# A change to a kernel

A Trainium2 kernel in Tile. Each change is traced through the code before it is run; then its result is given, and at the end why.

## The inputs

From the reference program:

~~~python
D_MODEL = 2048
BATCH = 1
SEQ = 256
DEPTH = 1
HEAD_DIM = 128
ATTN_WIDTH = D_MODEL // 2
ATTN_HEADS = ATTN_WIDTH // HEAD_DIM
CONV_WIDTH = D_MODEL - ATTN_WIDTH
CONV_GROUPS = CONV_WIDTH // HEAD_DIM
MIX_WIDTH = ATTN_WIDTH + CONV_WIDTH
IN_WIDTH = 3 * ATTN_WIDTH + 2 * CONV_WIDTH
DILATED_PATTERNS = ((128, 1), (512, 4), (2048, 16))
CONV_KERNEL = 31
D_FF = 5632
ROPE_THETA = 10000.0
NORM_EPS = 1e-6
N_MOD = 9
MASK_VALUE = -1e30
kernel_name = "hybrid_dilated_attn_conformer_conv_macaron"
_first_inputs = setup_inputs
_narrow_inputs = setup_inputs
~~~

The reference program's inputs, by name, type and shape:

~~~text
x: float32 [1, 256, 2048]
c: float32 [1, 2048]
w_ada: float32 [1, 2048, 18432]
b_ada: float32 [1, 18432]
ffn1_pre_g: float32 [1, 2048]
ffn1_w_gate: float32 [1, 2048, 5632]
ffn1_w_up: float32 [1, 2048, 5632]
ffn1_w_down: float32 [1, 5632, 2048]
ffn1_post_g: float32 [1, 2048]
mix_pre_g: float32 [1, 2048]
w_in: float32 [1, 2048, 5120]
conv_w: float32 [1, 31, 1024]
conv_b: float32 [1, 1024]
conv_ln_g: float32 [1, 1024]
conv_ln_b: float32 [1, 1024]
attn_out_g: float32 [1, 1024]
conv_out_g: float32 [1, 1024]
w_out: float32 [1, 2048, 2048]
mix_post_g: float32 [1, 2048]
ffn2_pre_g: float32 [1, 2048]
ffn2_w_gate: float32 [1, 2048, 5632]
ffn2_w_up: float32 [1, 2048, 5632]
ffn2_w_down: float32 [1, 5632, 2048]
ffn2_post_g: float32 [1, 2048]
~~~

## The kernel

This version passes the check below.

~~~python
from contextlib import ExitStack
import numpy as np
import concourse.bass as bass
import concourse.tile as tile
from concourse import mybir
from concourse._compat import with_exitstack
F32 = mybir.dt.float32
F32R = mybir.dt.float32r
AF = mybir.ActivationFunctionType
ALU = mybir.AluOpType
AX = mybir.AxisListType
PSUM = bass.MemoryType.PSUM
P = 128
D = 2048
S = 256
NT = S // P
F = 5632
NK = D // P
BLK = 512
HD = 128
HEADS = 8
HB = 4
AW = 1024
CW = 1024
NCT = CW // P
TAPS = 31
PAD = TAPS // 2
EPS = 1e-6
CH = 2
MW = 1024
JF = 4
TAIL1 = 7
TAIL_AT1 = (("hh2", "hl2"), ("hh3", "hl3"), ("gs", "ac"))
HEAD1 = 8
HEAD_AT1 = (("ah0", "al0"), ("ah1", "al1"), ("ah2", "al2"), ("ah3", "al3"))
HEAD_AT2 = TAIL_AT2 = (("ah0", "ah1"), ("ah2", "ah3"), ("al2", "al3"), ("ah5", "al5"))
CRATE = 1.8
LRATE = 0.72
MRATE = 0.8
RD = 2
AD = 2
UD = 1
RAW = 7
HILO = 4
SLOT = -(-4 * (S + 2 * PAD) // 64) * 64
STAGES1 = ((0, 4), (4, 8), (8, 12), (12, 16))
STAGES2 = ((0, 4), (4, 10), (10, 16))
@with_exitstack
def encoder_layer(ctx, tc, a, consts, out):
    nc = tc.nc
    keep = ctx.enter_context(tc.tile_pool(name="keep", bufs=1))
    wpool = ctx.enter_context(tc.tile_pool(name="wpool", bufs=HILO))
    mpool = ctx.enter_context(tc.tile_pool(name="mpool", bufs=2))
    work = ctx.enter_context(tc.tile_pool(name="work", bufs=1))
    psum = ctx.enter_context(tc.tile_pool(name="psum", bufs=3 * NT, space=PSUM))
    tpsum = ctx.enter_context(tc.tile_pool(name="tpsum", bufs=2, space=PSUM))
    dram = ctx.enter_context(tc.tile_pool(name="dram", bufs=1, space=bass.MemoryType.DRAM))
    def f32(t):
        return t.bitcast(F32)
    def tr_ps(name):
        return tpsum.tile([P, 512], F32, tag="tr", name=name)
    def mm_ps(name):
        return [psum.tile([P, BLK], F32, tag="mm", name=f"{name}_t{t}") for t in range(NT)]
    def small(name, n, dt=F32):
        return work.tile([P, n], dt, tag="small", bufs=12, name=name)
    def junk(name):
        return work.tile([P, BLK], F32, tag="junk", name=name)
    lanes = []
    def lane(gen, rate):
        entry = [gen, rate, 0.0]
        lanes.append(entry)
        return entry
    def step(entry):
        try:
            next(entry[0])
        except StopIteration:
            lanes.remove(entry)
    later = []
    def defer(chunks, fn):
        later.append([chunks, fn])
    def tick():
        for entry in list(later):
            entry[0] -= 1
            if entry[0] <= 0:
                later.remove(entry)
                entry[1]()
        for entry in list(lanes):
            entry[2] += entry[1]
            while entry[2] >= 1.0 and entry in lanes:
                entry[2] -= 1.0
                step(entry)
    def drain(entry):
        while entry in lanes:
            step(entry)
    def drain_all():
        for entry in list(lanes):
            drain(entry)
    ident = keep.tile([P, P], F32, name="ident")
    crow = work.tile([NK, P], F32, tag="rows", name="crow")
    nc.scalar.dma_start(crow, a["c"].rearrange("o (j p) -> (o j) p", p=P))
    nc.scalar.dma_start(ident, consts["ident"])
    ones = keep.tile([P, P], F32, name="ones")
    nc.vector.memset(ones, 1.0)
    mhalf = keep.tile([P, 1], F32, name="mhalf")
    nc.vector.memset(mhalf, -0.5)
    cact = keep.tile([P, NK], F32, name="cact")
    ps = tr_ps("ps_c")
    nc.tensor.transpose(ps[:, :NK], crow, ident[:NK, :NK])
    nc.scalar.activation(cact, ps[:, :NK], AF.Silu)
    pcols = {}
    def load_cols(names, i):
        rows = work.tile([P, P], F32, tag="rows", name=f"rows{i}")
        at = 0
        for name in names:
            n = a[name].shape[1] // P
            nc.gpsimd.dma_start(rows[at:at + n, :], a[name].rearrange("o (j p) -> (o j) p", p=P))
            pcols[name] = (at, n, i)
            at += n
        prm = keep.tile([P, sum(a[n].shape[1] for n in names) // P], F32, name=f"prm{i}")
        ps = tr_ps(f"ps_prm{i}")
        nc.tensor.transpose(ps[:, :at], rows[:at, :], ident[:at, :at])
        nc.scalar.copy(prm[:, :at], ps[:, :at])
        pcols[i] = prm
    def pcol(name, j=None):
        o, n, i = pcols[name]
        prm = pcols[i]
        return prm[:, o:o + n] if j is None else prm[:, o + j:o + j + 1]
    x = keep.tile([P, NT, D], F32, name="x")
    w_ada = a["w_ada"]
    b_ada = a["b_ada"]
    def mod_sum(vs, c0, n):
        both = mpool.tile([P, MW], F32, tag="acc", name=f"acc{vs[0]}_{c0}")
        nc.gpsimd.memset(both, 0.0)
        accs = []
        for m, v in enumerate(vs):
            n0 = v * D + c0
            acc = both[:, m * n:(m + 1) * n]
            nc.gpsimd.dma_start(acc[0:1, :], b_ada[0:1, n0:n0 + n])
            accs.append(acc)
        kt = CH * BLK // n
        for j0 in range(0, NK, kt):
            ws = []
            for v in vs:
                n0 = v * D + c0
                raw = wpool.tile([P, CH, BLK], F32, tag="raw", bufs=RAW, name=f"ada{v}_{c0}_{j0}")
                w = raw.rearrange("p a b -> p (a b)").rearrange("p (j n) -> p j n", n=n)
                nc.sync.dma_start(w, w_ada[j0 * P:(j0 + kt) * P, n0:n0 + n].rearrange(
                    "(j p) n -> p j n", p=P))
                ws.append(w)
            for j in range(kt):
                for w, acc in zip(ws, accs):
                    tc.keep_in_program_order(nc.vector.scalar_tensor_tensor(
                        acc, w[:, j, :], cact[:, j0 + j:j0 + j + 1], acc,
                        op0=ALU.mult, op1=ALU.add))
            for v in vs:
                yield
        return accs
    def mod_cols(vs, dsts, c0, n):
        accs = yield from mod_sum(vs, c0, n)
        for v, dst, acc in zip(vs, dsts, accs):
            for m in range(0, n, BLK):
                nj = min(BLK, n - m) // P
                ps = tr_ps(f"psc{v}_{c0 + m}")
                for j in range(nj):
                    nc.tensor.transpose(ps[:, j * P:(j + 1) * P], acc[:, m + j * P:m + (j + 1) * P],
                                        ident)
                jk = junk(f"jc{v}_{c0 + m}")
                for j in range(nj):
                    d = (c0 + m) // P + j
                    nc.scalar.activation(jk[:, :P], ps[:, j * P:(j + 1) * P], AF.Copy,
                                         accum_out=dst[:, d:d + 1])
    def affine_tiles(i):
        return (keep.tile([P, NK], F32, name=f"A{i}"), keep.tile([P, NK], F32, name=f"B{i}"))
    def mod_affine(vsh, vsc, gname, A, B, c0, n):
        if 2 * n <= MW:
            yield from mod_cols((vsc, vsh), (A, B), c0, n)
        else:
            yield from mod_cols((vsc,), (A,), c0, n)
            yield from mod_cols((vsh,), (B,), c0, n)
        j0, j1 = c0 // P, (c0 + n) // P
        nc.vector.scalar_tensor_tensor(A[:, j0:j1], A[:, j0:j1], 1.0, pcol(gname)[:, j0:j1],
                                       op0=ALU.add, op1=ALU.mult)
    def mod_gate(v, gname, factor, gc):
        for c0 in range(0, D, MW):
            yield from mod_cols((v,), (gc,), c0, MW)
        nc.vector.scalar_tensor_tensor(gc, gc, factor, pcol(gname), op0=ALU.mult, op1=ALU.mult)
    def gate_tile(gc, i):
        G = [slot(f"a{p}4", [P, NT, BLK], f"G{i}{p}") for p in "hl"]
        ps = tr_ps(f"psg{i}")
        nc.tensor.transpose(ps[:NK, :P], gc, ident)
        rows = work.tile([P, P], F32, tag="rows", name=f"grow{i}")
        nc.scalar.copy(rows[:NK, :], ps[:NK, :P])
        line = dram.tile([1, D], F32, name=f"gline{i}")
        nc.gpsimd.dma_start(line.rearrange("o (j p) -> (o j) p", p=P), rows[:NK, :])
        for m, g in enumerate(G):
            nc.gpsimd.dma_start(g.rearrange("p a b -> p (a b)"),
                                line[0:1, m * MW:(m + 1) * MW].to_broadcast([P, MW]))
        return G
    def slot(tag, shape, name, dt=F32):
        n = int(np.prod(shape[1:]))
        t = work.tile([P, SLOT if tag in ("ah5", "al5") else 4 * S], dt, tag=tag, name=name)[:, :n]
        if len(shape) == 3:
            t = t.rearrange("p (a b) -> p a b", b=shape[2])
        elif len(shape) == 4:
            t = t.rearrange("p (a b c) -> p a b c", b=shape[2], c=shape[3])
        return t
    class Parts:
        def __init__(self, base, tag, slots):
            self.base, self.tag, self.hi, self.lo = base, tag, [], []
            for i in slots:
                self.add(i)
        def add(self, i):
            self.put(len(self.hi), f"{self.tag}h{i}", f"{self.tag}l{i}")
        def put(self, n, hi, lo):
            for parts, tag, p in ((self.hi, hi, "h"), (self.lo, lo, "l")):
                parts.extend([None] * (n + 1 - len(parts)))
                parts[n] = slot(tag, [P, 4, S], f"{self.base}{p}{n}", F32R)
        def h(self, k, n=1):
            return self.hi[k // 4][:, k % 4:k % 4 + n, :]
        def l(self, k, n=1):
            return self.lo[k // 4][:, k % 4:k % 4 + n, :]
    def wchunk(w, r0, kt, cols, name, at=None):
        raw = wpool.tile([P, CH, BLK], F32, tag="raw", bufs=RAW, name=f"raw_{name}")
        if at is None:
            hi = wpool.tile([P, CH, BLK], F32R, tag="hi", name=f"hi_{name}")
            lo = wpool.tile([P, CH, BLK], F32R, tag="lo", name=f"lo_{name}")
        else:
            hi = slot(at[0], [P, CH, BLK], f"hi_{name}", F32R)
            lo = slot(at[1], [P, CH, BLK], f"lo_{name}", F32R)
        r, h, l = raw[:, :kt, :], hi[:, :kt, :], lo[:, :kt, :]
        n = BLK // len(cols)
        for m, n0 in enumerate(cols):
            nc.sync.dma_start(r[:, :, m * n:(m + 1) * n],
                              w[r0:r0 + kt * P, n0:n0 + n].rearrange("(j p) n -> p j n", p=P))
        nc.scalar.copy(h, r)
        nc.vector.tensor_tensor(l, r, f32(h), op=ALU.subtract)
        return h, l
    class Group:
        def __init__(self, ps, xT, w, k0, nk, n0, name, first=True, last=True, kx=0):
            self.ps, self.xT, self.w, self.k0, self.nk, self.name = ps, xT, w, k0, nk, name
            self.cols = n0 if isinstance(n0, tuple) else (n0,)
            self.first, self.last, self.kx = first, last, kx
            self.chunks = -(-nk // CH)
        def load(self, c, at=None):
            kt = min(CH, self.nk - c * CH)
            return wchunk(self.w, (self.k0 + c * CH) * P, kt, self.cols, f"{self.name}_{c}", at)
        def products(self, c, t, hl):
            ts = slice(t * P, (t + 1) * P)
            o = self.ps[t]
            for j in range(min(CH, self.nk - c * CH)):
                k = c * CH + j
                xh = self.xT.h(self.kx + k)[:, 0, ts]
                xl = self.xT.l(self.kx + k)[:, 0, ts]
                h, l = hl[0][:, j, :], hl[1][:, j, :]
                nc.tensor.matmul(o, xh, h, start=self.first and k == 0, stop=False)
                nc.tensor.matmul(o, xh, l, start=False, stop=False)
                nc.tensor.matmul(o, xl, h, start=False, stop=self.last and k == self.nk - 1)
    def load_all(work, places=()):
        return [g.load(c, places[n] if n < len(places) else None) for n, (g, c) in enumerate(work)]
    def in_step(work, places=(), hls=None):
        if hls is None:
            hls = load_all(work, places)
        for t in range(NT):
            for (g, c), hl in zip(work, hls):
                g.products(c, t, hl)
        for _ in work:
            tick()
    def group(*args, tail=0, places=(), **kw):
        g = Group(*args, **kw)
        for c in range(g.chunks - tail):
            in_step([(g, c)])
        if tail:
            in_step([(g, c) for c in range(g.chunks - tail, g.chunks)], places)
    def square_sum(src, dst, name):
        nc.scalar.activation(junk(name)[:, :src.shape[-1]], src, AF.Square, accum_out=dst)
    def rstd_parts(ssp, n, name, act=False, keep_in=None):
        k = ssp.shape[-1]
        ms = small(f"s_{name}", 1)
        r = work.tile([P, 1], F32, tag=keep_in, bufs=NT, name=name) if keep_in else small(name, 1)
        if act:
            nc.scalar.activation(junk(f"j_{name}")[:, :k], ssp, AF.Copy, scale=1.0 / n, bias=EPS / k,
                                 accum_out=ms)
        else:
            nc.vector.tensor_reduce(ms, ssp, axis=AX.X, op=ALU.add)
            nc.vector.tensor_scalar(ms, ms, 1.0 / n, EPS, op0=ALU.mult, op1=ALU.add)
        nc.gpsimd.tensor_tensor(r, ms, mhalf, op=ALU.pow)
        return r
    def split_to(dst, k, n, src, ts=slice(0, S)):
        hi, lo = dst.h(k, n)[:, :, ts], dst.l(k, n)[:, :, ts]
        nc.scalar.copy(hi, src)
        nc.vector.tensor_tensor(lo, src, f32(hi), op=ALU.subtract)
    def pre_norm(hT, rs, A, B, j0, j1, i, t0=0, t1=NT):
        n = (t1 - t0) * P
        for j in range(j0, j1, 2):
            ps = tr_ps(f"pst{i}_{j}_{t0}")
            for t in range(t0, t1):
                xn = work.tile([P, 2 * P], F32, tag="xn", bufs=3, name=f"xn{i}_{j}_{t}")
                nc.vector.tensor_scalar(xn, x[:, t, j * P:(j + 2) * P], rs[t], None, op0=ALU.mult)
                for jj in range(2):
                    o = jj * S + (t - t0) * P
                    nc.tensor.transpose(ps[:, o:o + P], xn[:, jj * P:(jj + 1) * P], ident)
            hf = work.tile([P, 2, S], F32, tag="hf", bufs=2, name=f"hf{i}_{j}_{t0}")
            h = hf[:, :, :n]
            for jj in range(2):
                o = ps[:, jj * S:jj * S + n]
                nc.scalar.activation(h[:, jj, :], o, AF.Identity,
                                     bias=B[:, j + jj:j + jj + 1], scale=A[:, j + jj:j + jj + 1])
            split_to(hT, j, 2, h, slice(t0 * P, t1 * P))
    def transposed(src, ps, n=2):
        for jj in range(n):
            for t in range(NT):
                nc.tensor.transpose(ps[:, jj * S + t * P:jj * S + (t + 1) * P],
                                    src[:, t, jj * P:(jj + 1) * P], ident)
        return ps.rearrange("p (j s) -> p j s", s=S)
    def post_block(f, ssp, G, t, db):
        square_sum(f[db][:, t, :], ssp[:, t * 4 + db:t * 4 + db + 1], "jp")
        nc.vector.tensor_tensor(f[db][:, t, :], f[db][:, t, :], G[db // 2][:, db % 2, :],
                                op=ALU.mult)
    def f_tiles(i, tags=("fs0", "fs1", "fs2", "fs3")):
        return [slot(tag, [P, NT, BLK], f"f{i}_{db}") for db, tag in enumerate(tags)]
    def post_rstd(ssp, i, t):
        return rstd_parts(ssp[:, t * 4:(t + 1) * 4], D, f"pr{i}_{t}")
    def post_add(f, r, i, t):
        sx = small(f"sx{i}_{t}", 4)
        for db in range(4):
            xs = x[:, t, db * BLK:(db + 1) * BLK]
            nc.vector.scalar_tensor_tensor(xs, f[db][:, t, :], r, xs, op0=ALU.mult, op1=ALU.add)
            square_sum(xs, sx[:, db:db + 1], "jx")
        return rstd_parts(sx, D, f"r{i}_{t}", keep_in="rx")
    def next_norm(hT, f, ssp, A, B, j1, i, evict):
        evict(0)
        rs = [post_add(f, post_rstd(ssp, i, 0), i, 0)]
        pre_norm(hT, rs, A, B, 0, JF, i, 0, 1)
        evict(1)
        rs.append(post_add(f, post_rstd(ssp, i, 1), i, 1))
        pre_norm(hT, rs, A, B, JF, j1, i, 0, 1)
        pre_norm(hT, rs, A, B, 0, j1, i, 1, 2)
        return rs
    def act_out(aT, i, gs, pu, name):
        k0 = 4 * len(aT.hi)
        ac = work.tile([P, NT, BLK], F32, tag="ac", name=f"ac{name}")
        for t in range(NT):
            nc.vector.tensor_tensor(ac[:, t, :], pu[t], gs[:, t, :], op=ALU.mult)
        def turn(q):
            src = transposed(ac[:, :, q * 256:(q + 1) * 256], tr_ps(f"pa{name}_{q}"))
            split_to(aT, k0 + 2 * q, 2, src)
        aT.add(i)
        defer(AD, lambda: turn(0))
        defer(AD + 1, lambda: turn(1))
    def gs_tile(name):
        return work.tile([P, NT, BLK], F32, tag="gs", name=f"gs{name}")
    def ffn_up(aT, slot_i, hT, wg, wu, b, i):
        pg = mm_ps(f"pg{i}_{b}")
        group(pg, hT, wg, 0, NK, b * BLK, f"g{i}_{b}")
        gs = gs_tile(f"{i}_{b}")
        for t in range(NT):
            nc.scalar.activation(gs[:, t, :], pg[t], AF.Silu)
        pu = mm_ps(f"pu{i}_{b}")
        group(pu, hT, wu, 0, NK, b * BLK, f"u{i}_{b}")
        act_out(aT, slot_i, gs, pu, f"{i}_{b}")
    def ffn_down(f, aT, wd, ba, bb, th, G, ssp, i):
        for db in range(4):
            pd = mm_ps(f"pd{i}_{th}_{db}")
            group(pd, aT, wd, ba * 4, (bb - ba) * 4, db * BLK, f"d{i}_{th}_{db}",
                  tail=TAIL1 if th == 1 and db == 3 else 0, places=TAIL_AT1)
            def evict(t, db=db, pd=pd):
                if th == 0:
                    nc.scalar.copy(f[db][:, t, :], pd[t])
                else:
                    nc.vector.tensor_tensor(f[db][:, t, :], pd[t], f[db][:, t, :], op=ALU.add)
                    post_block(f, ssp, G, t, db)
            if th == 1 and db == 3:
                return evict
            for t in range(NT):
                evict(t)
    ROUNDS = ((0, 6, (0, 1, 2, 3, 4, 5)), (6, 11, (0, 1, 2, 3, 5)))
    def ffn_start(hT, wg, wu, i, stages, mods_of, norm_of, last_lane, begin=None):
        nb = ROUNDS[0][1]
        aT = Parts(f"a{i}_0", "a", ())
        sums = {}
        for b in range(nb):
            for n, w in enumerate("gu"):
                sums[w, b] = slot(f"a{'hl'[n]}{b}" if b < 4 else f"fs{2 * (b - 4) + n}",
                                  [P, NT, BLK], f"sum{w}{i}_{b}")
        def open_group(w, b, s, ka, kb, ps, first=True, last=True):
            wt = wg if w == "g" else wu
            return Group(ps, hT, wt, ka, kb - ka, b * BLK, f"{w}{i}_{b}_{s}_{ka}", kx=ka,
                         first=first, last=last)
        def run(g):
            for c in range(g.chunks):
                in_step([(g, c)])
        order = [(w, b) for b in range(nb) for w in "gu"]
        for s, (k0, k1) in enumerate(stages):
            begun, ahead = {}, 0
            if s == 0 and begin:
                begun, ahead = begin(open_group, run, order)
            nxt = None
            if s + 1 < len(stages):
                nxt = lane(mods_of(s + 1), 4 * (stages[s + 1][1] - k1) / (nb * (k1 - k0) - 2 - ahead))
            else:
                lane(*last_lane)
            for w, b in order:
                if nxt is not None and (w, b) == order[-1]:
                    drain(nxt)
                    norm_of(s + 1)
                ps, ka = begun.get((w, b), (None, k0))
                if ps is None:
                    ps = mm_ps(f"p{w}{i}_{b}_{s}")
                if ka < k1:
                    run(open_group(w, b, s, ka, k1, ps, first=ka == k0))
                dst = sums[w, b]
                for t in range(NT):
                    if s == 0:
                        nc.scalar.copy(dst[:, t, :], ps[t])
                    else:
                        nc.vector.tensor_tensor(dst[:, t, :], ps[t], dst[:, t, :], op=ALU.add)
                if s + 1 == len(stages):
                    if w == "g":
                        gs = gs_tile(f"{i}_{b}")
                        for t in range(NT):
                            nc.scalar.activation(gs[:, t, :], dst[:, t, :], AF.Silu)
                    else:
                        act_out(aT, ROUNDS[0][2][b], gs, [dst[:, t, :] for t in range(NT)], f"{i}_{b}")
        return aT
    def ffn_rest(hT, aT, wg, wu, wd, gate, i):
        for th, (ba, bb, slots) in enumerate(ROUNDS):
            if th > 0:
                aT = Parts(f"a{i}_{th}", "a", ())
                for b in range(ba, bb):
                    ffn_up(aT, slots[b - ba], hT, wg, wu, b, i)
            else:
                f = f_tiles(i)
                ssp = small(f"ssp{i}", 8)
            G = gate() if th == 1 else None
            evict = ffn_down(f, aT, wd, ba, bb, th, G, ssp, i)
        return f, ssp, evict
    A1, B1 = affine_tiles(1)
    A2, B2 = affine_tiles(2)
    A3, B3 = affine_tiles(3)
    def stage_mods(vsh, vsc, gname, A, B, k0, k1):
        while k0 < k1:
            n = min(BLK // P, k1 - k0)
            yield from mod_affine(vsh, vsc, gname, A, B, k0 * P, n * P)
            k0 += n
    def ffn1_mods(s):
        return stage_mods(0, 1, "ffn1_pre_g", A1, B1, *STAGES1[s])
    def ffn2_mods(s):
        return stage_mods(6, 7, "ffn2_pre_g", A3, B3, *STAGES2[s])
    sx = [small(f"sx0_{t}", 4) for t in range(NT)]
    first = ffn1_mods(0)
    for n in range(4 * STAGES1[0][1]):
        next(first)
        if n % 2 == 1 and n < 8:
            db = n // 2
            for t in range(NT):
                xs = x[:, t, db * BLK:(db + 1) * BLK]
                nc.sync.dma_start(xs, a["x"][t * P:(t + 1) * P, db * BLK:(db + 1) * BLK])
                square_sum(xs, sx[t][:, db:db + 1], "jx")
        if n == 0:
            load_cols(("ffn1_pre_g", "mix_pre_g", "ffn2_pre_g", "ffn1_post_g", "mix_post_g",
                       "ffn2_post_g"), 0)
    rs = [rstd_parts(sx[t], D, f"r0_{t}", act=True, keep_in="rx") for t in range(NT)]
    for _ in first:
        pass
    nc.vector.memset(work.tile([P, 16], F32, name="gap"), 0.0)
    hT = Parts("h1", "h", range(4))
    pre_norm(hT, rs, A1, B1, *STAGES1[0], "1_0")
    def begin2(open_group, run, order):
        in_step(ahead2, hls=hls2 + load_all(ahead2[4:]))
        return {k: (g.ps, STAGES2[0][1]) for k, g in heads2.items()}, len(ahead2)
    load_cols(("conv_b", "conv_ln_g", "conv_ln_b", "attn_out_g", "conv_out_g"), 1)
    g1, g2, g3 = [keep.tile([P, NK], F32, name=f"gc{i}") for i in (1, 2, 3)]
    def later_mods():
        yield from mod_gate(2, "ffn1_post_g", 0.5, g1)
        for c0 in range(0, D, MW):
            yield from mod_affine(3, 4, "mix_pre_g", A2, B2, c0, MW)
        yield from mod_gate(5, "mix_post_g", 1.0, g2)
    aT = ffn_start(hT, a["ffn1_w_gate"], a["ffn1_w_up"], 1, STAGES1, ffn1_mods,
                   lambda s: pre_norm(hT, rs, A1, B1, *STAGES1[s], f"1_{s}"),
                   (later_mods(), LRATE))
    f, ssp, evict = ffn_rest(hT, aT, a["ffn1_w_gate"], a["ffn1_w_up"], a["ffn1_w_down"],
                             lambda: gate_tile(g1, 1), 1)
    drain_all()
    QC = BLK // 2
    hT = Parts("h2", "h", range(4))
    ps_c0 = mm_ps("pc0")
    c0 = Group(ps_c0, hT, a["w_in"], 0, NK, (3 * AW, 3 * AW + CW), "c0")
    ahead = [(c0, c) for c in range(HEAD1)]
    hls = load_all(ahead[:4], HEAD_AT1)
    rs = next_norm(hT, f, ssp, A2, B2, NK, 2, evict)
    in_step(ahead, hls=hls + load_all(ahead[4:]))
    w_in = a["w_in"]
    cos = work.tile([P, NT, HD // 2], F32, name="cos")
    sin = work.tile([P, NT, 2, HD // 2], F32, name="sin")
    lnc = work.tile([P, NT, S], F32, name="lnc")
    nc.sync.dma_start(cos, consts["cos"].rearrange("(t p) h -> p t h", p=P))
    nc.sync.dma_start(sin, consts["sin"].rearrange("(t p) (r h) -> p t r h", p=P, r=2))
    nc.sync.dma_start(lnc, consts["lnc"].rearrange("(t p) k -> p t k", p=P))
    cw = work.tile([P, NCT, TAPS], F32, name="cw")
    cwr = work.tile([TAPS, CW], F32, tag="gs", name="cwr")
    nc.sync.dma_start(cwr, a["conv_w"])
    for ct in range(NCT):
        ps = tr_ps(f"pcw{ct}")
        nc.tensor.transpose(ps[:, :TAPS], cwr[:, ct * P:(ct + 1) * P], ident[:TAPS, :TAPS])
        nc.scalar.copy(cw[:, ct, :], ps[:, :TAPS])
    UW = S + 2 * PAD
    uT = [slot(f"a{p}5", [P, 4, UW], f"uT{p}") for p in "hl"]
    co = [slot(f"ah{i}", [P, 4, S], f"co{i}") for i in range(2)]
    attn = [slot(f"ah{2 + i}", [P, NT, BLK], f"attn{i}") for i in range(2)]
    for u in uT:
        nc.gpsimd.memset(u[:, :, :PAD], 0.0)
        nc.gpsimd.memset(u[:, :, PAD + S:], 0.0)
    def in_group(o, name):
        ps = mm_ps(f"p{name}")
        group(ps, hT, w_in, 0, NK, o, name)
        return ps
    def conv():
        for ct in range(0, NCT, 2):
            for k in range(TAPS):
                for c in (ct, ct + 1):
                    d = co[c // 4][:, c % 4, :]
                    src = uT[c // 4][:, c % 4, k:k + S]
                    w = cw[:, c, k:k + 1]
                    if k == 0:
                        nc.vector.tensor_scalar(d, src, w, pcol("conv_b", c), op0=ALU.mult,
                                                op1=ALU.add)
                    else:
                        nc.vector.scalar_tensor_tensor(d, src, w, d, op0=ALU.mult, op1=ALU.add)
                yield
    def rope_T(pt, name, tag):
        src = [p.rearrange("p (h r e) -> p h r e", h=HB, r=2) for p in pt]
        ra = gs_tile(f"ra_{name}")
        rb = work.tile([P, NT, BLK], F32, tag="ac", name=f"rb_{name}")
        rav = ra.rearrange("p t (h r e) -> p t h r e", h=HB, r=2)
        rbv = rb.rearrange("p t (h r e) -> p t h r e", h=HB, r=2)
        c = [cos[:, t, None, None, :].to_broadcast([P, HB, 2, HD // 2]) for t in range(NT)]
        for t in range(NT):
            nc.vector.tensor_tensor(rav[:, t], src[t], c[t], op=ALU.mult)
            for r in range(2):
                sg = sin[:, t, r, None, :].to_broadcast([P, HB, HD // 2])
                nc.vector.tensor_tensor(rbv[:, t, :, r, :], src[t][:, :, 1 - r, :], sg, op=ALU.mult)
            nc.gpsimd.tensor_tensor(ra[:, t, :], ra[:, t, :], rb[:, t, :], op=ALU.add)
        T = slot(tag, [P, HB, S], f"T{name}")
        def turn(q):
            pst = transposed(ra[:, :, q * 256:(q + 1) * 256], tr_ps(f"prt_{name}_{q}"))
            nc.scalar.copy(T[:, 2 * q:2 * q + 2, :], pst)
        defer(RD, lambda: turn(0))
        defer(RD + 1, lambda: turn(1))
        return T
    scale = HD ** -0.5
    v_of = {}
    sa = small("sa", 4)
    def attention(hb, qT, kT):
        eTs = [slot(f"al{2 + i}", [P, 2, NT, S], f"eT{hb}_{i}") for i in range(2)]
        sms, zs = {}, {}
        def scores(h):
            pss = tr_ps(f"pss{hb}_{h}")
            for t in range(NT):
                nc.tensor.matmul(pss[:, t * S:(t + 1) * S], qT[:, h, t * P:(t + 1) * P], kT[:, h, :],
                                 start=True, stop=True)
            sm = work.tile([P, NT, S], F32, tag="hf", bufs=2, name=f"sm{hb}_{h}")
            nc.vector.scalar_tensor_tensor(sm, pss.rearrange("p (t k) -> p t k", k=S), scale, lnc,
                                           op0=ALU.mult, op1=ALU.add)
            nmx = small(f"nmx{hb}_{h}", NT)
            nc.vector.tensor_reduce(nmx, sm, axis=AX.X, op=ALU.max, negate=True)
            z = work.tile([P, NT], F32, tag="z", bufs=5, name=f"z{hb}_{h}")
            for t in range(NT):
                nc.scalar.activation(sm[:, t, :], sm[:, t, :], AF.Exp, bias=nmx[:, t:t + 1], scale=1.0,
                                     accum_out=z[:, t:t + 1])
            nc.vector.reciprocal(z, z)
            sms[h], zs[h] = sm, z
        def turn(h):
            pse = tr_ps(f"pse{hb}_{h}")
            for kt in range(NT):
                for t in range(NT):
                    nc.tensor.transpose(pse[:, kt * S + t * P:kt * S + (t + 1) * P],
                                        sms[h][:, t, kt * P:(kt + 1) * P], ident)
            nc.scalar.copy(eTs[h // 2][:, h % 2], pse.rearrange("p (k s) -> p k s", s=S))
        def output(h):
            eT, v = eTs[h // 2][:, h % 2], v_of[hb]
            pso = tr_ps(f"pso{hb}_{h}")
            for t in range(NT):
                for kt in range(NT):
                    nc.tensor.matmul(pso[:, t * HD:(t + 1) * HD], eT[:, kt, t * P:(t + 1) * P],
                                     v[:, kt, h * HD:(h + 1) * HD], start=(kt == 0), stop=(kt == NT - 1))
            for t in range(NT):
                nc.scalar.activation(attn[hb][:, t, h * HD:(h + 1) * HD], pso[:, t * HD:(t + 1) * HD],
                                     AF.Copy, scale=zs[h][:, t:t + 1])
        for _ in range(RD + 1):
            yield
        for n in range(HB + 1):
            if n < HB:
                scores(n)
                yield
            if n > 0:
                turn(n - 1)
                yield
        while hb not in v_of:
            yield
        for h in range(HB):
            output(h)
            yield
        for t in range(NT):
            square_sum(attn[hb][:, t, :], sa[:, t * 2 + hb:t * 2 + hb + 1], "ja")
    mT = Parts("m", "h", ())
    def attn_parts(hb, hi, lo):
        mT.put(hb, hi, lo)
        for q in range(2):
            k = hb * 4 + 2 * q
            src = transposed(attn[hb][:, :, q * 256:(q + 1) * 256], tr_ps(f"pma{k}"))
            h = work.tile([P, 2, S], F32, tag="hf", bufs=2, name=f"hfm_{k}")
            for jj in range(2):
                nc.scalar.activation(h[:, jj, :], src[:, jj, :], AF.Copy,
                                     scale=pcol("attn_out_g", k + jj))
            split_to(mT, k, 2, h)
            yield
    def heads(hb):
        qT = rope_T(in_group(hb * BLK, f"q{hb}"), f"q{hb}", f"fs{2 * hb}")
        kT = rope_T(in_group(AW + hb * BLK, f"k{hb}"), f"k{hb}", f"fs{2 * hb + 1}")
        def chain():
            yield from attention(hb, qT, kT)
            yield
            yield from attn_parts(hb, *(("fs0", "fs1") if hb == 0 else ("hh1", "hl1")))
        att = chain()
        if hb == 1:
            att = lane(att, 1.0)
        pv = in_group(2 * AW + hb * BLK, f"v{hb}")
        v = slot(f"al{hb}", [P, NT, BLK], f"v{hb}")
        for t in range(NT):
            nc.scalar.copy(v[:, t, :], pv[t])
        v_of[hb] = v
        return att
    def chan_sum(src, name):
        ps = tr_ps(name)
        for ct in range(NCT):
            nc.tensor.matmul(ps[:, :S], ones, src(ct), start=(ct == 0), stop=(ct == NCT - 1))
        return ps[:, :S]
    def co_at(ct):
        return co[ct // 4][:, ct % 4, :]
    def rstd_cols(ps, n, name):
        rep = work.tile([P, S], F32, tag="ln", name=f"rep{name}")
        nc.scalar.activation(rep, ps, AF.Copy, scale=1.0 / n, bias=EPS)
        yield
        pt = tr_ps(f"pt{name}")
        for t in range(NT):
            nc.tensor.transpose(pt[:, t * P:(t + 1) * P], rep[:, t * P:(t + 1) * P], ident)
        r = small(f"rc{name}", NT)
        nc.vector.tensor_copy(r, pt.rearrange("p (t s) -> p t s", s=P)[:, :NT, 0])
        nc.gpsimd.tensor_tensor(r, r, mhalf.to_broadcast([P, NT]), op=ALU.pow)
        return r
    def layer_norm():
        sqt = [slot(f"a{p}5", [P, 4, S], f"sq{p}") for p in "hl"]
        def sq(ct):
            return sqt[ct // 4][:, ct % 4, :]
        mu = work.tile([P, S], F32, tag="ln", name="mu")
        nc.scalar.activation(mu, chan_sum(co_at, "psmu"), AF.Copy, scale=1.0 / CW)
        yield
        for ct in range(NCT):
            nc.vector.tensor_tensor(co_at(ct), co_at(ct), mu, op=ALU.subtract)
            nc.scalar.activation(sq(ct), co_at(ct), AF.Square)
            if ct % 4 == 3:
                yield
        yield
        rl = yield from rstd_cols(chan_sum(sq, "psvar"), CW, "l")
        yield
        ps = tr_ps("psrl")
        for t in range(NT):
            nc.tensor.matmul(ps[:, t * P:(t + 1) * P], rl[:, t:t + 1].to_broadcast([P, P]), ident,
                             start=True, stop=True)
        rlr = work.tile([P, S], F32, tag="ln", name="rlr")
        nc.scalar.copy(rlr, ps[:, :S])
        yield
        for ct in range(NCT):
            c = co_at(ct)
            nc.vector.tensor_tensor(c, c, rlr, op=ALU.mult)
            nc.scalar.activation(c, c, AF.Silu, bias=pcol("conv_ln_b", ct),
                                 scale=pcol("conv_ln_g", ct))
            if ct % 2 == 1:
                yield
        for ct in range(0, NCT, 2):
            if ct % 4 == 0:
                mT.put(2 + ct // 4, f"hh{2 + ct // 4}", f"hl{2 + ct // 4}")
            h = work.tile([P, 2, S], F32, tag="hf", bufs=2, name=f"hfc_{ct}")
            for jj in range(2):
                nc.scalar.activation(sq(ct + jj), co_at(ct + jj), AF.Square)
                nc.vector.tensor_scalar(h[:, jj, :], co_at(ct + jj), pcol("conv_out_g", ct + jj), None,
                                        op0=ALU.mult)
            split_to(mT, 8 + ct, 2, h)
            yield
        rc["conv"] = yield from rstd_cols(chan_sum(sq, "pscr"), CW, "c")
    def conv_chain():
        yield from conv()
        conv_entry[1] = 1.0
        while 1 not in v_of:
            yield
        yield from layer_norm()
    rc = {}
    conv_entry = None
    for g in range(CW // QC):
        ps = in_group((3 * AW + g * QC, 3 * AW + CW + g * QC), f"c{g}") if g else ps_c0
        gs = gs_tile(f"c{g}")
        ac = work.tile([P, NT, BLK], F32, tag="ac", name=f"cac{g}")
        for t in range(NT):
            nc.scalar.activation(gs[:, t, :QC], ps[t][:, QC:], AF.Sigmoid)
            nc.vector.tensor_tensor(ac[:, t, :QC], ps[t][:, :QC], gs[:, t, :QC], op=ALU.mult)
        def turn(g=g, ac=ac):
            nonlocal conv_entry
            src = transposed(ac[:, :, :QC], tr_ps(f"pcu{g}"))
            c = 2 * (g % 2)
            nc.scalar.copy(uT[g // 2][:, c:c + 2, PAD:PAD + S], src)
            if g == 0:
                conv_entry = lane(conv_chain(), CRATE)
        defer(UD, turn)
    G2 = gate_tile(g2, 2)
    att0 = lane(heads(0), 1.0)
    att1 = heads(1)
    drain(att0)
    att1[1] = 1.4
    mods = lane(ffn2_mods(0), MRATE)
    f = f_tiles("m", ("fs2", "fs3", "al0", "al1"))
    ssp = small("sspm", 8)
    w_out = a["w_out"]
    pos = [mm_ps(f"po{db}") for db in range(3)]
    for db in range(3):
        group(pos[db], mT, w_out, 0, 4, db * BLK, f"oa{db}", last=False)
    drain(att1)
    ra = [rstd_parts(sa[:, t * 2:t * 2 + 2], AW, f"ra{t}") for t in range(NT)]
    for db in range(4):
        if db < 3:
            po = pos[db]
            group(po, mT, w_out, 4, 4, db * BLK, f"ob{db}", first=False, kx=4)
        else:
            po = mm_ps("po3")
            group(po, mT, w_out, 0, 8, db * BLK, "oa3")
        for t in range(NT):
            nc.scalar.activation(f[db][:, t, :], po[t], AF.Copy, scale=ra[t])
    drain(conv_entry)
    drain(mods)
    r2 = rc["conv"]
    pcs = [None] * 4
    def conv_group(db):
        pcs[db] = mm_ps(f"pc{db}")
        return Group(pcs[db], mT, w_out, 8, 8, db * BLK, f"oc{db}", kx=8)
    def evict_c(db, t):
        nc.vector.scalar_tensor_tensor(f[db][:, t, :], pcs[db][t], r2[:, t:t + 1],
                                       f[db][:, t, :], op0=ALU.mult, op1=ALU.add)
        post_block(f, ssp, G2, t, db)
    for db in range(2):
        g = conv_group(db)
        for c in range(g.chunks):
            in_step([(g, c)])
        for t in range(NT):
            evict_c(db, t)
    both = [conv_group(db) for db in (2, 3)]
    in_step([(g, c) for g in both for c in range(g.chunks)], TAIL_AT2)
    def evict(t):
        for db in (2, 3):
            evict_c(db, t)
    hT = Parts("h3", "h", range(4))
    heads2 = {}
    for w, b in (("g", 0), ("u", 0), ("g", 1)):
        heads2[w, b] = Group(mm_ps(f"p{w}2_{b}_0"), hT, a["ffn2_w_gate" if w == "g" else "ffn2_w_up"], 0,
                             STAGES2[0][1], b * BLK, f"{w}2_{b}_0_0")
    ahead2 = [(g, c) for g in heads2.values() for c in range(g.chunks)]
    hls2 = load_all(ahead2[:4], HEAD_AT2)
    rs = next_norm(hT, f, ssp, A3, B3, STAGES2[0][1], 3, evict)
    aT = ffn_start(hT, a["ffn2_w_gate"], a["ffn2_w_up"], 2, STAGES2, ffn2_mods,
                   lambda s: pre_norm(hT, rs, A3, B3, *STAGES2[s], f"3_{s}"),
                   (mod_gate(8, "ffn2_post_g", 0.5, g3), 0.3), begin2)
    f, ssp, evict = ffn_rest(hT, aT, a["ffn2_w_gate"], a["ffn2_w_up"], a["ffn2_w_down"],
                             lambda: gate_tile(g3, 3), 2)
    for t in range(NT):
        evict(t)
        r = post_rstd(ssp, 4, t)
        for db in range(4):
            s = slice(db * BLK, (db + 1) * BLK)
            o = f[db][:, t, :]
            nc.vector.scalar_tensor_tensor(o, o, r, x[:, t, s], op0=ALU.mult, op1=ALU.add)
            nc.sync.dma_start(out[t * P:(t + 1) * P, s], o)
def _constants():
    half = HD // 2
    inv = np.float32(10000.0) ** (-np.arange(half, dtype=np.float32) / np.float32(half))
    ang = np.arange(S, dtype=np.float32)[:, None] * inv.astype(np.float32)[None, :]
    ang = ang.astype(np.float64)
    i = np.arange(S)[:, None]
    j = np.arange(S)[None, :]
    count = np.zeros((S, S), np.int64)
    for window, dilation in ((128, 1), (512, 4), (2048, 16)):
        n = window // (2 * dilation)
        count += ((i - j) % dilation == 0) & (np.abs(i - j) // dilation <= n)
    lnc = np.where(count > 0, np.log(np.maximum(count, 1)), -1e30)
    return {
        "ident": np.eye(P, dtype=np.float32),
        "cos": np.cos(ang).astype(np.float32),
        "sin": np.concatenate([-np.sin(ang), np.sin(ang)], axis=1).astype(np.float32),
        "lnc": lnc.astype(np.float32),
    }
_LAYERED = ("w_ada", "ffn1_w_gate", "ffn1_w_up", "ffn1_w_down", "w_in", "conv_w", "w_out",
            "ffn2_w_gate", "ffn2_w_up", "ffn2_w_down", "x")
_INS = ("x", "c", "w_ada", "b_ada", "ffn1_pre_g", "ffn1_w_gate", "ffn1_w_up", "ffn1_w_down",
        "ffn1_post_g", "mix_pre_g", "w_in", "conv_w", "conv_b", "conv_ln_g", "conv_ln_b",
        "attn_out_g", "conv_out_g", "w_out", "mix_post_g", "ffn2_pre_g", "ffn2_w_gate",
        "ffn2_w_up", "ffn2_w_down", "ffn2_post_g")
def kernel(**inputs):
    import concourse.bacc as _bacc
    from concourse.bass_utils import run_bass_kernel_spmd as _run
    nc = _bacc.Bacc("TRN2", target_bir_lowering=False, num_devices=1)
    arrays, a, consts = {}, {}, {}
    for name in _INS:
        v = np.ascontiguousarray(inputs[name])
        if name in _LAYERED:
            v = v.reshape(v.shape[1:])
        arrays[f"in_{name}"] = v
        a[name] = nc.dram_tensor(f"in_{name}", v.shape, mybir.dt.from_np(v.dtype),
                                 kind="ExternalInput").ap()
    for name, v in _constants().items():
        arrays[f"const_{name}"] = v
        consts[name] = nc.dram_tensor(f"const_{name}", v.shape, mybir.dt.from_np(v.dtype),
                                      kind="ExternalInput").ap()
    out = nc.dram_tensor("out", (S, D), F32, kind="ExternalOutput").ap()
    with tile.TileContext(nc) as tc:
        encoder_layer(tc, a, consts, out)
    r = _run(nc, [arrays], core_ids=[0])
    return r.results[0]["out"].reshape(1, S, D)
~~~

## The check

Each version is built for the chip and then run in the instruction-level simulator with its race detector on. The run must end, and the outputs must be finite and agree with the reference within bounds. A version can fail by a data race, a semaphore race, a deadlock, NaN or inf, wrong values, a read of memory that it has not written, or a refusal by the build. The simulator fills memory that was never written with NaN and refuses most reads of bytes that still belong to an earlier tile. Tile gives a tile its slot at its first write; tiles of one tag take their slots in the order in which the code first writes them, while other ready work may be reordered; a deadlock over slots is found when the kernel is built.

## Change 1, to the kernel above

~~~diff
--- before.py
+++ after.py
@@ -44,6 +44,7 @@
 HILO = 4
 SLOT = -(-4 * (S + 2 * PAD) // 64) * 64
 STAGES1 = ((0, 4), (4, 8), (8, 12), (12, 16))
+EARLY = 2
 STAGES2 = ((0, 4), (4, 10), (10, 16))
 @with_exitstack
 def encoder_layer(ctx, tc, a, consts, out):
@@ -447,8 +448,8 @@
     def ffn2_mods(s):
         return stage_mods(6, 7, "ffn2_pre_g", A3, B3, *STAGES2[s])
     sx = [small(f"sx0_{t}", 4) for t in range(NT)]
-    first = ffn1_mods(0)
-    for n in range(4 * STAGES1[0][1]):
+    first = stage_mods(0, 1, "ffn1_pre_g", A1, B1, 0, EARLY)
+    for n in range(2 * EARLY):
         next(first)
         if n % 2 == 1 and n < 8:
             db = n // 2
@@ -464,7 +465,21 @@
         pass
     nc.vector.memset(work.tile([P, 16], F32, name="gap"), 0.0)
     hT = Parts("h1", "h", range(4))
-    pre_norm(hT, rs, A1, B1, *STAGES1[0], "1_0")
+    pre_norm(hT, rs, A1, B1, 0, EARLY, "1_0")
+    def begin1(open_group, run, order):
+        k1 = STAGES1[0][1]
+        gs = {}
+        rest = stage_mods(0, 1, "ffn1_pre_g", A1, B1, EARLY, k1)
+        for w, b in order[:3]:
+            gs[w, b] = open_group(w, b, 0, 0, k1, mm_ps(f"p{w}1_{b}_0"))
+        for g in gs.values():
+            in_step([(g, 0)])
+        for _ in rest:
+            pass
+        pre_norm(hT, rs, A1, B1, EARLY, k1, "1_0b")
+        for g in gs.values():
+            in_step([(g, 1)])
+        return {k: (g.ps, k1) for k, g in gs.items()}, 2 * len(gs)
     def begin2(open_group, run, order):
         in_step(ahead2, hls=hls2 + load_all(ahead2[4:]))
         return {k: (g.ps, STAGES2[0][1]) for k, g in heads2.items()}, len(ahead2)
@@ -477,7 +492,7 @@
         yield from mod_gate(5, "mix_post_g", 1.0, g2)
     aT = ffn_start(hT, a["ffn1_w_gate"], a["ffn1_w_up"], 1, STAGES1, ffn1_mods,
                    lambda s: pre_norm(hT, rs, A1, B1, *STAGES1[s], f"1_{s}"),
-                   (later_mods(), LRATE))
+                   (later_mods(), LRATE), begin1)
     f, ssp, evict = ffn_rest(hT, aT, a["ffn1_w_gate"], a["ffn1_w_up"], a["ffn1_w_down"],
                              lambda: gate_tile(g1, 1), 1)
     drain_all()
~~~

### Trace

1. The hunks in order.
 - Hunk 1 adds the constant `EARLY = 2`.
 - Hunk 2 makes `first` a `stage_mods(..., 0, EARLY)` and shortens the opening loop to `range(2 * EARLY)`. That loop also issues the loads of `x` and the writes of `sx` (tag `small`).
 - Hunk 3 narrows the first `pre_norm` to columns 0 to EARLY and adds `begin1`. This touches tags `mm` (PSUM, 6 slots), `tr` (2), `raw`, `hi`, `lo`, `acc`, `xn`, `hf`, the tile `hh0`/`hl0`, and A1, B1.
 - Hunk 4 passes `begin1` to `ffn_start`.

2. How often does `first` yield? `stage_mods` takes `n = min(BLK // P, k1 - k0)` = min(4, 2) = 2, so `mod_affine` gets c0 = 0, n = 256. Because 2 * 256 <= 1024, `mod_cols((vsc, vsh), ...)` runs as one pass.
 In `mod_sum`, `kt = CH * BLK // n` = 1024 // 256 = 4, so j0 takes 0, 4, 8, 12, and each trip yields twice. The total is 8 yields.
 The earlier form had n = 512, kt = 2, 8 trips and 16 yields, which matched `range(16)`. The new `range(4)` calls `next` four times, so no StopIteration occurs, and `for _ in first: pass` consumes the rest. The generator itself comes out complete.

3. What else hangs on that loop? The body holds `if n % 2 == 1 and n < 8:` with `db = n // 2`, and the load `nc.sync.dma_start(xs, a["x"][..., db * BLK:(db + 1) * BLK])`.
 By hand with `range(4)`:
 - n = 0: calls `load_cols`.
 - n = 1: db = 0, loads x columns 0 to 511 for t = 0 and 1 and writes `sx[t][:, 0:1]`.
 - n = 2: nothing.
 - n = 3: db = 1, columns 512 to 1023, `sx[t][:, 1:2]`.
 The loop ends there. The trips n = 5 and n = 7, which carried db = 2 and db = 3, no longer exist.

4. Does any other line load those columns? The tile is `x = keep.tile([P, NT, D], ...)`. Its other writer is `post_add`, through `scalar_tensor_tensor(xs, f[db][:, t, :], r, xs, ...)`, which reads the old value first. `begin1` has no DMA of `a["x"]`. So x[:, :, 1024:2048] is never written before it is read, and `sx0_0` and `sx0_1` have columns 2 and 3 never written.

5. Who reads first? `rs = [rstd_parts(sx[t], D, f"r0_{t}", act=True, keep_in="rx") ...]` runs right after the loop. With `act`, k = 4, and `nc.scalar.activation(junk(...)[:, :k], ssp, AF.Copy, scale=1.0 / n, bias=EPS / k, accum_out=ms)` reads all four columns.
 Are those bytes left from another tile? `sx0_0` and `sx0_1` are the first two tiles of tag `small` (12 slots), so each takes a fresh slot with no earlier owner. The refusal for another tile's bytes therefore does not apply; the bytes hold the NaN fill.

6. How does it spread? The Trainium skill's ScalarE tables page says the accumulator output adds the fp32 results along the free dim, so one NaN column makes `ms` NaN in every partition. `nc.gpsimd.tensor_tensor(r, ms, mhalf, op=ALU.pow)` then gives a NaN `r` for both t.
 `pre_norm` multiplies `x[:, t, j * P:(j + 2) * P]` by `rs[t]`, so every `xn`, and with it all of `hT`, is NaN even for the loaded columns. The first matmul of `g1_0` and all later stages carry it. The unloaded half of x would add NaN again in `post_add`.

7. Could the build stop earlier over slots? `begin1` calls `mm_ps` for `order[:3]`, that is (g,0), (u,0), (g,1), taking 3 * NT = 6 tiles of tag `mm`, exactly `bufs=3 * NT`. `tpsum` holds the other two banks.
 Nothing else takes `mm` before those are evicted. `ffn_start` goes through `order` from (g,0): ps is found, ka = 4 = k1, so `run` is skipped and `nc.scalar.copy(dst[:, t, :], ps[t])` frees it before (u,1) needs a slot.
 The transposes in `rest` and in the second `pre_norm` use `tr` only. No cycle appears.

8. Are the operands of the two-part matmul groups ready? Chunk 0 reads k = 0, 1, written by `pre_norm(..., 0, EARLY, "1_0")`. Chunk 1 reads k = 2, 3, written by `pre_norm(..., EARLY, k1, "1_0b")` before `in_step([(g, 1)])`.
 `start` is set at k = 0 only and `stop` at k = 3, each group has its own banks, and nothing opens a second group in those banks. The accumulation bits stay intact.

9. Is the second modulation pass in bounds? c0 = 256, n = 256: `acc = both[:, m * n:(m + 1) * n]` uses columns 0 to 511 of 1024, and `nj` = 2 gives d = 2, 3. A1 and B1 columns 2, 3 are written before the second `pre_norm` reads them, and `pcol` slices [:, 2:4] of a loaded tile.
 The `raw` view with kt = 4 and n = 256 fills 1024 floats. All of this closes.

10. Is the lane rate sound? `ahead` returns 2 * 3 = 6, so the rate is 4 * 4 / (6 * 4 - 2 - 6) = 16 / 16 = 1, and `drain(nxt)` finishes any remainder. No fault there. `tick` inside `begin1` finds no lanes or deferred work yet.

11. Weighing. `begin1` holds up in slots, banks, accumulation and indices. The shortened opening loop drops the loads of x for db = 2 and 3, on every schedule. The first consumer is the ScalarE accumulation over `sx`, where the never-written NaN fill enters the statistic and then every activation. The cause is an unwritten read, but in fresh memory it shows as NaN rather than as a refusal for an earlier tile's bytes. The forecast is a failure by NaN, with the unwritten-read class as the near alternative.

Verdict before the run: it produces NaN or inf (chance of passing: 2 in 100).

### Result

The version read memory that it had not written, or went out of bounds.

~~~text
RuntimeError: Attempt to read data for sbuf tensor sx0_0_94 (id: 18) accessed memory that's partially uninitialized
~~~

## Trying a fix

Steps 3 to 5 found this fault. `sx0_0_94 (id: 18)` is the tile `sx0_0`: two of its four columns are unwritten, hence "partially uninitialized". Step 2's 8 yields are the trips the loop needs; `range(2 * EARLY)` takes 4.

~~~diff
--- before.py
+++ after.py
@@ -450,5 +450,5 @@
     sx = [small(f"sx0_{t}", 4) for t in range(NT)]
     first = stage_mods(0, 1, "ffn1_pre_g", A1, B1, 0, EARLY)
-    for n in range(2 * EARLY):
+    for n in range(4 * EARLY):
         next(first)
         if n % 2 == 1 and n < 8:
~~~

With `EARLY = 2` the loop runs 8 trips, so n = 1, 3, 5 and 7 load all four blocks of `x` and fill `sx0_0` and `sx0_1`. `first` yields exactly 8 times, so no StopIteration escapes. The risk is a fault that the early stop hid in `begin1`: six `mm` slots are held open across the second modulation pass. That pass uses only `tr` banks, and the slots are evicted in order, so a pass is likely. Chance of passing: 91 in 100.

The patched version passed the check.

The pass confirms that eight trips write all of `sx0_0` and `sx0_1` and load all of `x`, and that `begin1` meets no further fault in this check; the patched version was not run on a chip. The patch cures the fault and gives up no part of the change. The bound still hangs on `EARLY`: with 1, `range(4 * EARLY)` would end at n = 3 again, so loads of `x` in a loop of their own would be sturdier.

## Why change 1 failed

The simulator refuses a float32 activation's read of SBUF that was never written, whoever owned the bytes before. The rule comes from the check's own list and from the message. Before the change, `range(4 * STAGES1[0][1])` protected these lines: its 16 trips passed n = 7, the last one that loads a block of `x`.

A chip would be harmed: by the code, nothing loads half of `x`, so the statistic and residual would come from leftover bytes (not run).

The trace in hindsight. The cause was found, but the kind of failure forecast was wrong: the run stopped at a refused read, not at NaN. Step 3 decided it, counting db = 0 and 1 only; step 5 named the activation that reads the tile.

Step 5 is right that no earlier tile owned the bytes and that they hold the NaN fill, but it leaves open whether the read is allowed: the read of `sx0_0` is itself refused. Step 11 goes wrong where it lets the fill enter the statistic and says: "in fresh memory it shows as NaN rather than as a refusal for an earlier tile's bytes". The spread in step 6 was therefore not reached. The pass of the patched version agrees with steps 7 to 10: `begin1`, with its 6 `mm` tiles and a rate of 1, stands there unchanged.

To carry over. When a change shortens a loop that steps a generator, list every other job in its body and check that the new trip count still reaches each of them, here the loads of `x` and columns of `sx` at odd n up to 7, as well as matching the yields.
